# Seven transformer stages: gated feed-forwards, mixer, sparse attention and gated convolution

A Trainium2 kernel in Tile, and a series of changes to it. Each change is traced through the code, then its result is given.

The kernel carries a 1024 by 512 state in eight SBUF tiles `X` through seven stages. Weights stream through `Weights`: `raw` chunks arrive by DMA, are split into a high and a low part in `hl` slots or, if marked aside, in side-pool ones, and `take` and `done` hand them to the projections, where `mm3` adds three products in a `pmm` PSUM tile. `Sums` squares tiles into `acc` and `sq`, sums across partitions with a matmul against `ones`, and spreads the reciprocal root through a `pbg` tile. Generators in `side_work` and `slow_work` and closures in `beside`, `left_over` and `deferred` interleave other work with the matmuls by fixing the order in which instructions are emitted. The framework derives semaphores and slot releases from the accesses to each tile.

## The kernel

This version passes the check below. Parts that the changes do not touch are left out, as marked.

~~~python
import math
from contextlib import ExitStack
import numpy as np
import concourse.bass as bass
import concourse.tile as tile
from concourse import mybir
from concourse._compat import with_exitstack
F32 = mybir.dt.float32
F32R = mybir.dt.float32r
BF = mybir.dt.bfloat16
I32 = mybir.dt.int32
AF = mybir.ActivationFunctionType
ALU = mybir.AluOpType
AX = mybir.AxisListType
P = 128
S = 512
D = 1024
ND = D // P
NT = S // P
DFF = 2816
EPS = 1e-6
NEG = -1e30
STAGES = ("ffn1", "mix", "ffn2", "dsa", "ffn3", "conv", "ffn4")
MIX_COLS = {}
# ... lines 25 to 29 left out
DSA_COLS = {"q": 0, "k": 1024, "v": 1280, "qi": 1536, "ki": 2048, "wi": 2112}
C_ID, C_INV, C_PERM, C_ZSEL, C_EXP, C_MASK, C_ROPC, C_ROPS, C_END = (
    0, 128, 130, 258, 458, 714, 1866, 2378, 2890)
C_KEEP = C_PERM
# ... lines 34 to 60 left out
class Weights:
    NRAW, NHL = 3, 4
    def __init__(self, nc, raw_pool, hl_pool, aside_pools, plan):
        self.nc, self.rp, self.hp, self.ap = nc, raw_pool, hl_pool, aside_pools
        self.units = []
        self.chunks = []
        for key, src, kt, cols, subs, aside in plan:
            self.chunks.append((src, kt, cols, len(self.units) + len(subs)))
            for s in subs:
                self.units.append((key, len(self.chunks) - 1, s, aside))
        self.raw = {}
        self.parts = {}
        self.n_load = self.n_split = self.n_take = self.n_done = self.n_ring = 0
        self.pool_lo = False
    def _load(self):
        src, kt, cols, _ = self.chunks[self.n_load]
        t = self.rp.tile([P, kt, cols], F32, tag="raw", name=f"raw{self.n_load}")
# ... lines 78 to 88 left out
    def pump(self, most=None):
        nc = self.nc
        todo = len(self.units) if most is None else most
        while self.n_split < min(len(self.units), self.n_done + 2 * self.NHL) and todo:
# ... lines 93 to 100 left out
            hi, lo = (p.tile(shape, F32R, tag=t, name=f"{t}{self.n_split}") for p, t in pools)
# ... lines 102 to 108 left out
    def take(self, key):
        if self.n_split <= self.n_take:
            self.pump()
        assert self.units[self.n_take][0] == key, (self.units[self.n_take][0], key)
        got = self.parts.pop(self.n_take)
        self.n_take += 1
        return got
    def done(self):
        self.n_ring -= not self.units[self.n_done][3]
        self.n_done += 1
        self.pump()
def chunk_T(key, w, k0, kt, c0, cols, aside=False):
    src = w[k0 * P:(k0 + kt) * P, c0:c0 + cols].rearrange("(k p) c -> p k c", p=P)
    subs = [(0, kt, c, min(c + P, cols)) for c in range(0, cols, P)]
    return (key, src, kt, cols, subs, aside)
def chunk_N(key, w, k0, kt, c0, cols):
    src = w[k0 * P:(k0 + kt) * P, c0:c0 + cols].rearrange("(k p) c -> p k c", p=P)
    subs = [(k, k + 2, 0, cols) for k in range(0, kt, 2)]
    return (key, src, kt, cols, subs, False)
HALVES = ((0, 12), (12, 10))
def plan_out(key, w):
    plan = [chunk_T(key, w, 0, ND, c, 256) for c in range(0, D - 256, 256)]
    plan.append(chunk_T(key, w, 0, ND, D - 256, P))
    return plan + [chunk_T(key, w, k, ND // 2, D - P, P, True) for k in (0, ND // 2)]
def plan_ffn(n, wg, wu, wd, aside=True):
    plan = []
    for t0, nt in HALVES:
# ... lines 136 to 146 left out
def plan_mix(A):
    w = A["w_in"][0]
    C = MIX_COLS
# ... lines 150 to 156 left out
    def qk(n):
        return [chunk_T("mix", w, 0, ND, C["qk"] + o + 256 * n, 256) for o in (0, 1024)]
# ... lines 159 to 171 left out
def plan_dsa(A):
    w = A["attn_w_in_2"][0]
    C = DSA_COLS
# ... lines 175 to 188 left out
def body(ctx: ExitStack, tc: tile.TileContext, A: dict, consts: bass.AP, out: bass.AP,
# ... lines 190 to 193 left out
    cp = ctx.enter_context(tc.tile_pool(name="cst", bufs=1))
    bp = ctx.enter_context(tc.tile_pool(name="big", bufs=1))
    rawp = ctx.enter_context(tc.tile_pool(name="raw", bufs=Weights.NRAW))
    hlp = ctx.enter_context(tc.tile_pool(name="hl", bufs=Weights.NHL))
    tp = ctx.enter_context(tc.tile_pool(name="tmp", bufs=4))
    sp = ctx.enter_context(tc.tile_pool(name="side", bufs=2))
    sp1 = ctx.enter_context(tc.tile_pool(name="side1", bufs=2))
    cl = ctx.enter_context(tc.tile_pool(name="col", bufs=8))
    pmm = ctx.enter_context(tc.tile_pool(name="pmm", bufs=4, space=bass.MemoryType.PSUM))
    pbg = ctx.enter_context(tc.tile_pool(name="pbg", bufs=1, space=bass.MemoryType.PSUM))
    uniq = [0]
    def nm(s):
        uniq[0] += 1
        return f"{s}_{uniq[0]}"
    def big(tag, dt=F32, shape=(P, S)):
        return bp.tile(list(shape), dt, tag=tag, name=nm(tag))
    def tmp(shape=(P, S), dt=F32):
        return tp.tile(list(shape), dt, tag="t", name=nm("t"))
    def side(tag, shape, dt=F32):
        return sp.tile(list(shape), dt, tag=tag, name=nm(tag))
    def colt(shape=(P, 4)):
        return cl.tile(list(shape), F32, tag="col", name=nm("col"))
    def pm():
        return pmm.tile([P, S], F32, tag="mm", name=nm("mm"))
    def pb(tag):
        return pbg.tile([P, 1024], F32, tag=tag, name=nm(tag))
# ... lines 220 to 234 left out
    W = Weights(nc, rawp, hlp, (((sp, "ada_w"), (sp, "ada_w")), ((sp1, "wide"), (sp1, "wide"))), plan)
# ... lines 236 to 240 left out
    cst = cp.tile([P, C_KEEP], F32, tag="cst", name="cst")
    nc.scalar.dma_start(cst, consts[:, 0:C_KEEP])
    ident = cst[:, C_ID:C_ID + P]
    masks = cp.tile([P, 1152], BF, tag="masks", name="masks")
    nc.gpsimd.dma_start(masks, consts[:, C_MASK:C_MASK + 1152])
    dram = ctx.enter_context(tc.tile_pool(name="dram", bufs=1, space=bass.MemoryType.DRAM))
    inv_col, sgn_col = cst[:, C_INV:C_INV + 1], cst[:, C_INV + 1:C_INV + 2]
    W.pump()
    ones = cp.tile([P, P], F32, tag="ones", name="ones")
    nc.vector.memset(ones, 1.0)
    mhalf = cp.tile([P, 4], F32, tag="mhalf", name="mhalf")
# ... lines 252 to 264 left out
    assert at == P
    rowsB = tmp((P, P))
    nc.vector.memset(rowsB, 0.0)
    nc.scalar.dma_start(rowsB[0:64, :], A["conv_w"][0].rearrange("l (r p) -> (l r) p", p=P))
    nc.scalar.dma_start(rowsB[64:72, :], A["c_2"].rearrange("l (r p) -> (l r) p", p=P))
    for i, n in enumerate(("attn_q_norm_g_2", "attn_k_norm_g_2", "idx_k_ln_g_2", "idx_k_ln_b_2")):
        for h in range(2):
            nc.scalar.dma_start(rowsB[72 + i:73 + i, 64 * h:64 * h + 64], A[n])
    gb = cp.tile([P, 1], F32, tag="gb", name="gb")
    nc.vector.memset(gb, 0.0)
    nc.scalar.dma_start(gb[0:4, :], A["mlstm_i_bias"].rearrange("o h -> h o"))
    nc.scalar.dma_start(gb[32:36, :], A["mlstm_f_bias"].rearrange("o h -> h o"))
    cA = cp.tile([P, P], F32, tag="cA", name="cA")
    cB = cp.tile([P, P], F32, tag="cB", name="cB")
    for rows, cols in ((rowsA, cA), (rowsB, cB)):
        ps = pm()
        nc.tensor.transpose(ps[:, :P], rows, ident)
        nc.vector.tensor_copy(cols, ps[:, :P])
    def gcol(n, d, n_cols=1):
        c = colA[n] + d
        return cA[:, c:c + n_cols]
    half_post = {}
    for n in ("ffn1_post_g", "ffn2_post_g"):
        half_post[n] = cp.tile([P, ND], F32, tag="h" + n, name="h" + n)
        nc.vector.tensor_scalar(half_post[n], gcol(n, 0, ND), 0.5, None, op0=ALU.mult)
    X = [big(f"X{d}") for d in range(ND)]
    table = [None]
    def act(o, i, f, **kw):
        want = "nle" if f in (AF.Exp, AF.Ln) else "silu" if f == AF.Silu else "sig" if f == AF.Sigmoid else "sin" if f == AF.Sin else None
        if want is not None and want != table[0]:
            if want == "nle":
                nc.scalar.preload_act_table_set("natural_log_exp_and_others")
            table[0] = want
        nc.scalar.activation(o, i, f, **kw)
    csilu = cp.tile([P, ND], F32, tag="csilu", name="csilu")
    act(csilu, cB[:, 64:72], AF.Silu)
    class Sums:
        def __init__(self):
            self.acc = self.r = None
            self.n = [0, 0]
            self.rest = {}
            self.work = {}
        def square(self, t, h=None):
            c = cols_of(h)
            if self.n[h or 0] == 0:
                self.acc = self.acc or side("acc", (P, S))
                sq = self.acc
            else:
                sq = side("sq", (P, S))
            nc.scalar.activation(sq[:, c], t[:, c], AF.Square)
            for i in (0, 1) if h is None else (h,):
                self.n[i] += 1
            return sq
        def add(self, t, final, eng=None, h=None, sq=None):
            c = cols_of(h)
            sq = sq or self.square(t, h)
            if final:
                self.rest[h] = sq
            elif sq is not self.acc:
                (eng or nc.vector).tensor_tensor(self.acc[:, c], self.acc[:, c], sq[:, c], op=ALU.add)
        def gather(self, h=None):
            ps = pb("B" if h else "A")
            blocks = range(NT) if h is None else range(2 * h, 2 * h + 2)
            rest = {j: self.rest.get(j // 2, self.rest.get(None)) for j in blocks}
            todo = [(j, self.acc, rest[j] is None) for j in blocks]
            todo += [(j, rest[j], True) for j in blocks if rest[j] is not None]
            for i, (j, t, stop) in enumerate(todo):
                nc.tensor.matmul(ps[:, P * j:P * (j + 1)], t[:, P * j:P * (j + 1)], ones, start=i == 0,
                                 stop=stop, skip_group_check=True)
            v, y = colt(), colt()
            c = slice(blocks[0], blocks[-1] + 1)
            nc.vector.tensor_scalar(v[:, c], ps[:, P * blocks[0]:P * blocks[-1] + 1:P], 1.0 / D, EPS,
                                    op0=ALU.mult, op1=ALU.add)
            nc.gpsimd.tensor_tensor(y[:, c], v[:, c], mhalf[:, c], op=ALU.pow)
            self.work[h] = ps, blocks, c, v, y
        def root(self, h=None):
            _, _, c, v, y = self.work[h]
            z = colt()
            self.r = self.r or colt()
            nc.vector.tensor_tensor(z[:, c], y[:, c], y[:, c], op=ALU.mult)
            nc.vector.scalar_tensor_tensor(z[:, c], v[:, c], -0.5, z[:, c], op0=ALU.mult, op1=ALU.mult)
            nc.vector.scalar_tensor_tensor(self.r[:, c], z[:, c], 1.5, y[:, c], op0=ALU.add, op1=ALU.mult)
        def columns(self):
            self.gather()
            self.root()
        def spread(self, h=None):
            ps, blocks = self.work[h][:2]
            for j in blocks:
                nc.tensor.matmul(ps[:, S + P * j:S + P * (j + 1)], self.r[:, j:j + 1].to_broadcast([P, P]),
                                 ident, start=True, stop=True)
            return ps[:, S:2 * S]
    def cols_of(h):
        return slice(0, S) if h is None else slice(256 * h, 256 * h + 256)
    def mm3(ps, whi, wlo, hhi, hlo, start, stop):
        nc.tensor.matmul(ps, whi, hhi, start=start, stop=False)
        nc.tensor.matmul(ps, whi, hlo, start=False, stop=False)
        nc.tensor.matmul(ps, wlo, hhi, start=False, stop=stop)
    side_work = []
    slow_work = []
    deferred = []
    def step():
        todo, deferred[:] = deferred[:], []
        for f in todo:
            f()
        if side_work:
            try:
                next(side_work[0])
            except StopIteration:
                side_work.pop(0)
    def slow_step():
        if slow_work:
            try:
                next(slow_work[0])
            except StopIteration:
                slow_work.pop(0)
    def finish_side():
        while side_work or deferred:
            step()
    def one_T(key, rhs, m=P):
# ... lines 384 to 388 left out
        return ps
    beside = []
    def proj_T(key, n, rhs, evac, group=0, m=P, late=None, got=None, end=None):
        K = len(rhs)
        if group:
            parts = [W.take(key) for _ in range(group)]
            pss = [pm() for _ in range(group)]
            def products(c, ks, h):
                (hi, lo), ps, t = parts[c], pss[c], cols_of(h)
                for k in ks:
                    mm3(ps[:hi.shape[2], t], hi[:, k, :], lo[:, k, :], rhs[k][0][:, t], rhs[k][1][:, t],
                        k == 0, k == K - 1)
            cut = K - 3
            for k in range(K):
                t = cols_of(0)
                for w, x in ((0, 0), (1, 0), (0, 1)):
                    for c in range(group):
                        wt, ps = parts[c][w], pss[c]
                        nc.tensor.matmul(ps[:wt.shape[2], t], wt[:, k, :], rhs[k][x][:, t],
                                         start=k == 0 and w + x == 0, stop=k == K - 1 and x == 1)
                if beside:
                    beside.pop(0)()
            for k in range(cut):
                for c in range(group):
                    products(c, [k], 1)
            for c, ps in enumerate(pss):
                products(c, range(cut, K), 1)
                step()
                if late is None:
                    evac(c, ps)
                else:
                    if c == 0:
                        late.columns()
                    if c == group - 2:
                        got(late.spread())
                        for b in range(c):
                            evac(b, pss[b])
                    if c >= group - 2:
                        evac(c, ps)
                W.done()
        for c in range(group, n):
            if end and c == n - 1:
                two = [W.take(key), W.take(key)]
                def products(ps, ks, h):
                    t = cols_of(h)
                    for k in ks:
                        (hi, lo), kk = two[k // (K // 2)], k % (K // 2)
                        mm3(ps[:, t], hi[:, kk, :], lo[:, kk, :], rhs[k][0][:, t], rhs[k][1][:, t], k == 0, k == K - 1)
                last_in_halves(products, K, lambda ps, h: evac(c, ps, h), end)
                W.done()
                W.done()
                break
            ps = one_T(key, rhs, m)
            step()
            evac(c, ps)
            W.done()
            slow_step()
    def last_in_halves(products, K, evac, sums):
        p0, p1 = pm(), pm()
        products(p0, range(K), 0)
        evac(p0, 0)
        products(p1, range(K // 2), 1)
        sums().gather(0)
        products(p1, range(K // 2, K), 1)
        sums().root(0)
        evac(p1, 1)
    def in_halves(sums, make, between=None):
        todo = between or [lambda: sums.gather(1), lambda: sums.root(1)]
        Rs = big("R")
        for _ in half_maker(sums, make, 0, Rs):
            if todo:
                todo.pop(0)()
        beside.append(lambda: [None for _ in half_maker(sums, make, 1, Rs)])
    def half_maker(sums, make, h, Rs):
        R = sums.spread(h)
        t = cols_of(h)
        nc.scalar.copy(Rs[:, t], R[:, t])
        made = [make(d, h, R, Rs) for d in range(ND)]
        next(made[0])
        for d in range(ND):
            if d + 1 < ND:
                next(made[d + 1])
            next(made[d])
            if d:
                next(made[d - 1], None)
            if d == ND - 1:
                next(made[d], None)
            yield
    def proj_N(key, kt, lhs, evac, mids=()):
        pss = [pm() for _ in range(NT)]
        for k0 in range(0, kt, 2):
# ... lines 480 to 492 left out
            if k0 + 2 < kt:
                W.done()
        for j in range(NT):
            evac(j, pss[j])
        W.done()
    def split(hi, lo, src):
        nc.scalar.copy(hi, src)
        nc.vector.tensor_tensor(lo, src, hi.bitcast(F32), op=ALU.subtract)
    def h_tiles():
        return [(big(f"H{d}", F32R), big(f"L{d}", F32R)) for d in range(ND)]
    xs = [None]
    def x_square(d, h=None):
        if d == 0 and not h:
            xs[0] = Sums()
        return xs[0].square(X[d], h)
    def x_done(d, h=None, soon=True, sq=None):
        sq = sq or x_square(d, h)
        xs[0].add(X[d], d == ND - 1 and (soon or h == 1), nc.gpsimd if d < 5 or h is not None else nc.vector, h, sq)
    def gain_only(n):
        H = h_tiles()
        def make(d, h=None):
            hi, lo = H[d]
            g, t = gcol(n, d), cols_of(h)
            nc.scalar.activation(hi[:, t], X[d][:, t], AF.Copy, scale=g)
            return lambda: nc.vector.scalar_tensor_tensor(lo[:, t], X[d][:, t], g, hi.bitcast(F32)[:, t],
                                                          op0=ALU.mult, op1=ALU.subtract)
        return H, make
    def to_sbuf(ps, tag):
        t = big(tag)
        nc.scalar.copy(t, ps)
        return t
    left_over = []
    def times_norm(out, a, d, t, R, Rs):
        if d % 2:
            nc.gpsimd.tensor_tensor(out, a, Rs[:, t], op=ALU.mult)
        else:
            nc.vector.tensor_tensor(out, a, R[:, t], op=ALU.mult)
    def normed(gains, shift):
        H = h_tiles()
        def make(d, h, R, Rs):
            t = cols_of(h)
            hi, lo = H[d]
            xr = tmp()[:, t]
            times_norm(xr, X[d][:, t], d, t, R, Rs)
            yield
            nc.vector.tensor_scalar(xr, xr, gains(d), shift(d), op0=ALU.mult, op1=ALU.add)
            nc.scalar.copy(hi[:, t], xr)
            yield
            nc.vector.tensor_tensor(lo[:, t], xr, hi.bitcast(F32)[:, t], op=ALU.subtract)
        in_halves(xs[0], make, left_over)
        return H
    def ffn(key, H, late, down, end, closing=None):
        R = None
        def got(ps):
            nonlocal R
            R = to_sbuf(ps, "R")
        for half, (t0, nt) in enumerate(HALVES):
            acts = [(big(f"U{2 * i}", F32R), big(f"U{2 * i + 1}", F32R)) for i in range(nt)]
            sil = {}
            def evac(c, ps):
                q, up, i = c // 4, (c % 4) // 2, c % 2
                if not up:
                    s = tmp()
                    if late is not None:
                        nc.vector.tensor_tensor(s, ps, R, op=ALU.mult)
                        act(s, s, AF.Silu)
                    else:
                        act(s, ps, AF.Silu)
                    sil[2 * q + i] = s
                else:
                    s = sil.pop(2 * q + i)
                    nc.vector.tensor_tensor(s, s, ps, op=ALU.mult)
                    if late is not None:
                        nc.gpsimd.tensor_tensor(s, s, R, op=ALU.mult)
                    split(*acts[2 * q + i], s)
            proj_T(key, 2 * nt, H, evac, group=0 if half else 4, late=None if half else late, got=got)
            kh = nt // 2
            def products(ps, parts, ks, h=None):
                t = cols_of(h)
                for k in ks:
                    (hi, lo), kk = parts[k // kh], k % kh
                    mm3(ps[:, t], hi[:, kk, :], lo[:, kk, :], acts[k][0][:, t], acts[k][1][:, t], k == 0, k == nt - 1)
            for dp in range(0, ND - 2, 2):
                pss = [pm(), pm()]
                for part in range(2):
                    for i in range(2):
                        got = {part: W.take(key)}
                        if part and leaving:
                            give(leaving.pop(0))
                        products(pss[i], got, range(part * kh, part * kh + kh))
                        if part:
                            down(half, dp + i, pss[i])
                        W.done()
                        slow_step()
            for d in (ND - 2, ND - 1):
                if half and end and d == ND - 1:
                    if closing:
                        closing()
                    got = [W.take(key), W.take(key)]
                    last_in_halves(lambda ps, ks, h: products(ps, got, ks, h), nt,
                                   lambda ps, h: down(half, d, ps, h), end)
                    W.done()
                    W.done()
                    break
                ps = pm()
                for part in range(2):
                    got = {part: W.take(key)}
                    if part and leaving:
                        give(leaving.pop(0))
                    products(ps, got, range(part * kh, part * kh + kh))
                    if part:
                        down(half, d, ps)
                    W.done()
                    slow_step()
    def post_norm(F, sums, gains, more=None):
        def make(d, h, R, Rs):
            t = cols_of(h)
            times_norm(F[d][:, t], F[d][:, t], d, t, R, Rs)
            yield
            nc.vector.scalar_tensor_tensor(X[d][:, t], F[d][:, t], gains(d), X[d][:, t], op0=ALU.mult, op1=ALU.add)
            lo = more(d, h) if more else None
            square = x_square(d, h)
            yield
            if lo:
                lo()
            x_done(d, h, not more, square)
        if more:
            in_halves(sums, make)
            return
        Rs = big("U23")
        first = half_maker(sums, make, 0, Rs)
        next(first)
        sums.gather(1)
        next(first)
        sums.root(1)
        for _ in first:
            pass
        second = half_maker(sums, make, 1, Rs)
        next(second)
        next(second)
        xs[0].gather(0)
        next(second)
        xs[0].root(0)
        next(second)
        def go_on():
            next(second)
        left_over.extend([go_on] * 3 + [lambda: (next(second), next(second, None), xs[0].gather(1)),
                                        lambda: None, lambda: xs[0].root(1)])
    def ffn_block1(n, H, following):
        F = [None] * ND
        sums = Sums()
        def down(half, d, ps, h=None):
            t = cols_of(h)
            if half == 0:
                F[d] = big(f"F{d}")
                nc.scalar.copy(F[d], ps)
            else:
                nc.vector.tensor_tensor(F[d][:, t], F[d][:, t], ps[:, t], op=ALU.add)
                sums.add(F[d], d == ND - 1, nc.gpsimd if d < 5 else nc.vector, h)
        def closing():
            while slow_work:
                slow_step()
            if not following and "dsa" in stages:
                modulation_end()
        ffn(n, H, xs[0], down, lambda: sums, closing)
        H, make = gain_only(following) if following else (None, None)
        hp = half_post[f"{n}_post_g"]
        post_norm(F, sums, lambda d: hp[:, d:d + 1], make)
        return H
    arow = cp.tile([P, P], F32, tag="arow", name="arow")
    modc = cp.tile([P, 96], F32, tag="modc", name="modc")
    gsc = cp.tile([P, 4, ND], F32, tag="gsc", name="gsc")
    def modulation(layers=(0, 1)):
        todo = [(layer, cg, k) for layer in layers for cg in range(8) for k in range(ND)]
        loaded = {}
        def load(i):
            if i < len(todo):
                layer, cg, k = todo[i]
                loaded[i] = side("ada_w", (P, 768))
                nc.gpsimd.dma_start(loaded[i], A["ada_w_2"][layer, k * P:(k + 1) * P, 768 * cg:768 * (cg + 1)])
        waiting = []
        def reduce(layer, cg, acc):
            ps = pb("A")
            nc.tensor.matmul(ps[0:1, 0:512], ones[:, 0:1], acc[:, 0:512], start=True, stop=True)
            nc.tensor.matmul(ps[0:1, 512:768], ones[:, 0:1], acc[:, 512:768], start=True, stop=True)
            for h in range(2):
                row = side("sq", (P, S))
                nc.scalar.copy(row[0:1, 0:384], ps[0:1, 384 * h:384 * (h + 1)])
                r0 = 48 * layer + 6 * cg + 3 * h
                nc.sync.dma_start(arow[r0:r0 + 3, :], row[0:1, 0:384])
        load(0)
        for i, (layer, cg, k) in enumerate(todo):
            load(i + 1)
            w = loaded.pop(i)
            if k == 0:
                acc = sp1.tile([P, 768], F32, tag="wide", name=nm("wide"))
                nc.vector.tensor_scalar(acc, w, csilu[:, 0:1], None, op0=ALU.mult)
            else:
                nc.vector.scalar_tensor_tensor(acc, w, csilu[:, k:k + 1], acc, op0=ALU.mult, op1=ALU.add)
            if k == 1 and waiting:
                reduce(*waiting.pop())
            if k == ND - 1:
                waiting.append((layer, cg, acc))
            yield
        while waiting:
            reduce(*waiting.pop())
    def modulation_end():
        br = tmp((96, P))
        nc.sync.dma_start(br, A["ada_b_2"].rearrange("l (r p) -> (l r) p", p=P))
        nc.vector.tensor_tensor(br, arow[0:96], br, op=ALU.add)
        ps = pm()
        nc.tensor.transpose(ps[:, 0:96], br, ident[0:96, 0:96])
        nc.vector.tensor_copy(modc, ps[:, 0:96])
        for layer in range(2):
            for i, n in enumerate(("norm1_g_2", "norm2_g_2")):
                sc = modc[:, 48 * layer + 24 * i + 8:48 * layer + 24 * i + 16]
                nc.vector.scalar_tensor_tensor(gsc[:, 2 * layer + i, :], sc, 1.0,
                                               gcol(n, ND * layer, ND), op0=ALU.add, op1=ALU.mult)
    def mod(layer, what, d):
        c = 48 * layer + 8 * what + d
        return modc[:, c:c + 1]
    def ada_norm(layer, i):
        return normed(lambda d: gsc[:, 2 * layer + i, d:d + 1], lambda d: mod(layer, 3 * i, d))
    def gated(layer, i):
        def add(d, ps, h=None):
            t = cols_of(h)
            nc.vector.scalar_tensor_tensor(X[d][:, t], ps[:, t], mod(layer, 3 * i + 2, d), X[d][:, t],
                                           op0=ALU.mult, op1=ALU.add)
        return add
# ... lines 722 to 730 left out
    def ffn_block2(key, layer, is_last):
        H = ada_norm(layer, 1)
        add = gated(layer, 1)
        def down(half, d, ps, h=None):
            add(d, ps, h)
            if half:
                if is_last:
                    leaving.append(d)
                else:
                    x_done(d, h)
        ffn(key, H, None, down, None if is_last else lambda: xs[0])
        while leaving:
            give(leaving.pop(0))
    def conv_block(layer):
        H = ada_norm(layer, 0)
        add = gated(layer, 0)
        Z = [(big(f"U{2 * i}", F32R), big(f"U{2 * i + 1}", F32R)) for i in range(ND)]
        hold = {}
        def evac(c, ps):
            dp, what, i = c // 6, (c % 6) // 2, c % 2
            d = 2 * dp + i
            if what == 0:
                hold[i] = tmp()
                nc.scalar.copy(hold[i], ps)
            elif what == 1:
                t = hold[i]
                nc.vector.tensor_tensor(t, t, ps, op=ALU.mult)
                y = tmp()
                c0 = colA["conv_w_2"]
                w = [cA[:, c0 + ND * j + d:c0 + ND * j + d + 1] for j in range(3)]
                nc.scalar.activation(y, t, AF.Copy, scale=w[2])
                nc.vector.scalar_tensor_tensor(y[:, 1:], t[:, :S - 1], w[1], y[:, 1:], op0=ALU.mult, op1=ALU.add)
                nc.vector.scalar_tensor_tensor(y[:, 2:], t[:, :S - 2], w[0], y[:, 2:], op0=ALU.mult, op1=ALU.add)
                hold[i] = y
            else:
                y = hold.pop(i)
                nc.vector.tensor_tensor(y, y, ps, op=ALU.mult)
                split(*Z[d], y)
        proj_T("conv", 24, H, evac, group=4)
        def evac_out(d, ps, h=None):
            add(d, ps, h)
            x_done(d, h)
        proj_T("conv", ND, Z, evac_out, end=lambda: xs[0])
    def rstd_wide(out, v, t, scale, bias):
        act(t, v, AF.Ln, scale=scale, bias=bias)
        act(out, t, AF.Exp, scale=-0.5)
    def mixer(H, following):
        xsum = xs[0]
        keep = dram.tile([ND, P, S], F32, name="keep_x")
# ... lines 780 to 782 left out
        acol = cp.tile([P, NT, 4], F32, tag="acol", name="acol")
        gates_out = {}
        def gate_rows():
# ... lines 786 to 808 left out
            M = t2[0:4]
# ... lines 810 to 822 left out
        R = None
        rcol = cp.tile([P, 2, 4], F32, tag="rcol", name="rcol")
        def norms(ps):
            nonlocal R
            R = to_sbuf(ps, "R")
# ... lines 828 to 837 left out
        QK = {}
        def att_heads(hh):
# ... lines 840 to 859 left out
            def transposed(pr):
# ... lines 861 to 863 left out
                pt = sp1.tile([P, 768], F32, tag="wide", name=nm("wide"))
# ... lines 865 to 884 left out
        def values_and_gates():
# ... lines 886 to 898 left out
            for k in range(ND):
                mm3(ps[0:64], wg_hi[:, k, :], wg_lo[:, k, :], H[k][0], H[k][1], k == 0, k == ND - 1)
            gates = side("acc", (P, S))
            nc.vector.tensor_tensor(gates[0:36], ps[0:36], R[0:36], op=ALU.mult)
            nc.scalar.activation(gates[0:36], gates[0:36], AF.Identity, bias=gb[0:36, :])
        for hh in range(4):
            base = 6 * (hh % 2)
            QK[hh] = [big(f"U{base + i}") for i in range(6)]
            def evac(c, ps, hh=hh):
                t = QK[hh][c]
                nc.vector.tensor_tensor(t.rearrange("p (r n) -> p n r", r=4), ps.rearrange("p (n r) -> p n r", r=4),
                                        R.rearrange("p (n r) -> p n r", r=4), op=ALU.mult)
                x1 = t[0:32]
                t1, t2 = side("acc", (P, S)), side("sq", (P, S))
                nc.vector.stream_shuffle(t2[0:32], x1, [(i + 16) % 32 for i in range(32)])
                nc.gpsimd.tensor_tensor(t1[0:32], x1, ropc[0:32], op=ALU.mult)
                nc.gpsimd.tensor_tensor(t2[0:32], t2[0:32], rops[0:32], op=ALU.mult)
                nc.vector.tensor_tensor(x1, t1[0:32], t2[0:32], op=ALU.add)
            if hh:
                proj_T("mix", 6, H, evac)
            else:
                proj_T("mix", 6, H, evac, group=4, late=xsum, got=norms)
                values_and_gates()
            side_work.append(att_heads(hh))
        side_work.append(gate_rows())
        part = [None] * ND
        def evac_ga(d, ps):
            part[d] = big(f"X{d}")
            nc.vector.tensor_tensor(part[d], ps, R, op=ALU.mult)
# ... lines 928 to 935 left out
        def qk_tile(n, i, is_k):
            o = 4 * n + i + 2 * is_k
            return big(f"U{o}" if o < 12 else f"U{o + 8}")
        def evac_qk(n):
            def evac(c, ps):
                is_k, i = c // 2, c % 2
                t = 8 * is_k + 2 * n + i
                x, y = tmp(), qk_tile(n, i, is_k)
                w = [cB[:, 16 * j + t:16 * j + t + 1] for j in range(4)]
                b = gcol("conv_b", t)
                nc.vector.tensor_tensor(x, ps, R, op=ALU.mult)
                nc.scalar.activation(y, x, AF.Identity, scale=w[3], bias=b)
                for sh in (1, 2, 3):
                    nc.vector.scalar_tensor_tensor(y[:, sh:], x[:, :S - sh], w[3 - sh], y[:, sh:],
                                                   op0=ALU.mult, op1=ALU.add)
                qk[n, is_k, i] = y
# ... lines 952 to 980 left out
            def score(ps, o, j):
                for i in range(2):
                    nc.tensor.matmul(ps[:, o:o + S - P * j], k[i][:, P * j:P * (j + 1)], q[i][:, P * j:],
                                     start=(i == 0), stop=(i == 1))
            def weigh(t, ps):
                nc.vector.scalar_tensor_tensor(t, ps, 1.0 / 16.0, t, op0=ALU.mult, op1=ALU.mult)
# ... lines 987 to 1044 left out
        def sig(c, ps):
            s = gated_by[c] = tmp()
            nc.vector.tensor_tensor(s, ps, R, op=ALU.mult)
            act(s, s, AF.Sigmoid)
        proj_T("mix", ND, att, lambda d, ps: nc.vector.tensor_tensor(part[d], part[d], ps, op=ALU.mult))
        ML = [None] * ND
# ... lines 1051 to 1059 left out
            def tag(j, is_k):
                o = 4 * n + j + 2 * is_k
                return f"U{o}" if o < 12 else f"U{o + 8}"
# ... lines 1063 to 1086 left out
        F = [None] * ND
# ... lines 1088 to 1095 left out
        H, make = gain_only(following) if following else (None, None)
        post_norm(F, sums, lambda d: gcol("mix_post_g", d), make)
        return H
    trig = {}
    def angles():
        pos = big("F0", I32)
        nc.gpsimd.dma_start(pos, A["positions_2"].to_broadcast([P, S]))
        ang, k = big("F1"), big("F2")
        nc.vector.tensor_copy(ang, pos)
        nc.vector.tensor_scalar(ang, ang, inv_col, None, op0=ALU.mult)
        cos, sin = big("rc"), big("rs")
        magic = 12582912.0
        two_pi = 2.0 * math.pi
        c1 = 6.28125
        c2 = float((np.float32(two_pi - c1).view(np.uint32) & np.uint32(0xFFFFF000)).view(np.float32))
        c3 = two_pi - c1 - c2
        near_pi = float(np.float32(3.1415925))
        yield
        for o, turn, add in ((cos, 0.25, math.pi / 2), (sin, 0.0, 0.0)):
            nc.vector.tensor_scalar(k, ang, 1.0 / two_pi, turn, op0=ALU.mult, op1=ALU.add)
            nc.vector.tensor_scalar(k, k, magic, None, op0=ALU.add)
            nc.vector.tensor_scalar(k, k, -magic, None, op0=ALU.add)
            yield
            nc.vector.scalar_tensor_tensor(o, k, -c1, ang, op0=ALU.mult, op1=ALU.add)
            for c in (c2, c3):
                nc.vector.scalar_tensor_tensor(o, k, -c, o, op0=ALU.mult, op1=ALU.add)
            yield
            nc.vector.tensor_scalar(o, o, add, near_pi, op0=ALU.add, op1=ALU.min)
            nc.vector.tensor_scalar(o, o, -near_pi, None, op0=ALU.max)
            act(o, o, AF.Sin)
            yield
        nc.vector.tensor_scalar(sin, sin, sgn_col, None, op0=ALU.mult)
        trig["cos"], trig["sin"] = cos, sin
    def newton(y, v, scale, t):
        nc.vector.tensor_tensor(t, y, y, op=ALU.mult)
        nc.vector.scalar_tensor_tensor(t, v, -0.5 * scale, t, op0=ALU.mult, op1=ALU.mult)
        nc.vector.scalar_tensor_tensor(y, t, 1.5, y, op0=ALU.add, op1=ALU.mult)
    def dsa_block(layer):
        some = sp1.tile([P, 768], F32, tag="wide", name="dsa_consts")
        nc.scalar.dma_start(some[:, 0:C_MASK - C_ZSEL], consts[:, C_ZSEL:C_MASK])
        H = ada_norm(layer, 0)
# ... lines 1137 to 1150 left out
        QI = [big(f"U{i}") for i in range(4)]
        kiA, kiB = big("U4"), big("U5")
        KZ = [(big(f"U{6 + 2 * g}"), big(f"U{7 + 2 * g}")) for g in range(4)]
# ... lines 1154 to 1156 left out
        def evac_qi(c, ps):
            nc.scalar.copy(QI[c], ps)
            rope(QI[c])
        ready = []
        wcol = cp.tile([P, P], F32, tag="arow", name="wcol")[:, 0:8 * NT].rearrange("p (j h) -> p j h", h=8)
        def evac_ki(c, ps):
# ... lines 1163 to 1165 left out
            def rest():
# ... lines 1167 to 1175 left out
                nc.scalar.activation(v, x, AF.Square)
                def more():
                    p2 = pb("A")[:, 0:S]
                    nc.tensor.matmul(p2[0:64], ones[0:64, 0:64], v, start=True, stop=True)
                    nc.vector.tensor_scalar(v, p2[0:64], 1.0 / 64, EPS, op0=ALU.mult, op1=ALU.add)
                    act(y, v, AF.Ln)
                    act(y, y, AF.Exp, scale=-0.5)
                    newton(y, v, 1.0, side("acc", (P, S))[0:64])
                    nc.vector.tensor_tensor(x, x, y, op=ALU.mult)
                    nc.vector.tensor_scalar(x, x, cB[0:64, 74:75], cB[0:64, 75:76], op0=ALU.mult, op1=ALU.add)
                    def last():
                        nc.scalar.copy(kiA[0:64], x)
                        nc.scalar.copy(kiB[64:128], x)
                        ready.append(True)
                    rope(x, 64, last)
# ... lines 1191 to 1197 left out
        TAKEN = -3e38
# ... lines 1199 to 1250 left out
            def add():
                nc.tensor.matmul(ss[0:20, 0:S] if t >= 2 else ss[0:20, S:2 * S], zsel[:, t, :], sq,
                                 start=start, stop=stop)
            deferred.append(lambda: deferred.append(add))
        kraw = [big("F5"), big("F0")]
        def evac_k(c, ps):
# ... lines 1257 to 1260 left out
            def rest():
                v, y = tmp()[0:4], sp1.tile([P, 768], F32, tag="wide", name=nm("wide"))[0:4, 0:S]
# ... lines 1263 to 1265 left out
                newton(y, v, 1.0, tmp()[0:4])
                def more():
                    for t in range(2):
                        p1 = pm()
                        nc.tensor.matmul(p1, kexp[t], y, start=True, stop=True)
                        o = kraw[t]
                        nc.vector.tensor_tensor(o, o, p1, op=ALU.mult)
                        def last(t=t, o=o):
                            for i, (a, b) in ((0, KZ[2 * t]), (1, KZ[2 * t + 1])):
                                nc.scalar.copy(a[0:64], o[64 * i:64 * i + 64])
                                nc.scalar.copy(b[64:128], o[64 * i:64 * i + 64])
                        rope(o, then=last)
# ... lines 1278 to 1282 left out
        Q = [big(f"U{14 + i}") for i in range(8)]
        def evac_q(c, ps):
            nc.scalar.activation(Q[c], ps, AF.Copy, scale=cB[:, 72:73])
            squares(2 + c, ps, c == 0, c == 7)
            rope(Q[c])
        V = [big("F6"), big("F7")]
# ... lines 1289 to 1312 left out
        O = [(big(f"H{i}", F32R), big(f"L{i}", F32R)) for i in range(8)]
# ... lines 1314 to 1335 left out
        def transposed(u):
# ... lines 1337 to 1343 left out
            for i in range(2):
                pt = side("ada_w", (P, 768)) if i else sp1.tile([P, 768], F32, tag="wide", name=nm("wide"))
# ... lines 1346 to 1373 left out
        def evac_out(d, ps, h=None):
            add(d, ps, h)
            x_done(d, h)
# ... lines 1377 to 1394 left out
    for n, st in enumerate(stages):
        following = pre.get(stages[n + 1]) if n + 1 < len(stages) else None
        if st in ("ffn1", "ffn2"):
            if mod_layers and "ffn1" in stages:
                if st == "ffn2" and "dsa" in stages:
                    side_work.append(angles())
                slow_work.append(modulation([mod_layers.pop(0)]))
            H = ffn_block1(st, H, following)
        elif st == "mix":
            H = mixer(H, following)
        elif st == "dsa":
            if "ffn1" not in stages:
                modulation_end()
                for _ in angles():
                    pass
            dsa_block(0)
        elif st == "ffn3":
            if "dsa" not in stages:
                modulation_end()
            ffn_block2(st, 0, st == final_stage)
        elif st == "ffn4":
            if "conv" not in stages:
                modulation_end()
            ffn_block2(st, 1, st == final_stage)
        elif st == "conv":
            if "ffn3" not in stages:
                modulation_end()
            conv_block(1)
        if st == final_stage and st not in ("ffn3", "ffn4"):
            while beside or left_over:
                (beside or left_over).pop(0)()
            for d in range(ND):
                give(d)
_INS = ['x', 'ffn1_pre_g', 'ffn1_w_gate', 'ffn1_w_up', 'ffn1_w_down', 'ffn1_post_g', 'mix_pre_g',
        'w_in', 'conv_w', 'conv_b', 'mlstm_i_bias', 'mlstm_f_bias', 'mlstm_head_g', 'w_att_branch',
        'w_mlstm_branch', 'w_out', 'mix_post_g', 'ffn2_pre_g', 'ffn2_w_gate', 'ffn2_w_up',
        'ffn2_w_down', 'ffn2_post_g', 'c_2', 'positions_2', 'ada_w_2', 'ada_b_2', 'norm1_g_2',
        'norm2_g_2', 'attn_w_in_2', 'attn_q_norm_g_2', 'attn_k_norm_g_2', 'idx_k_ln_g_2',
        'idx_k_ln_b_2', 'attn_w_out_2', 'conv_w_in_2', 'conv_w_2', 'conv_w_out_2', 'ffn_w_gate_2',
        'ffn_w_up_2', 'ffn_w_down_2']
def build(inputs, first=0, last=len(STAGES)):
# ... lines 1436 to 1438 left out
    for name in _INS:
        a = np.ascontiguousarray(inputs[name])
        arrays[f"in_{name}_dram"] = a
        A[name] = nc.dram_tensor(f"in_{name}_dram", a.shape, mybir.dt.from_np(a.dtype), kind="ExternalInput").ap()
    arrays["consts_dram"] = shape_constants()
    consts = nc.dram_tensor("consts_dram", arrays["consts_dram"].shape, F32, kind="ExternalInput").ap()
    out = nc.dram_tensor("out_0_dram", (1, S, D), F32, kind="ExternalOutput").ap()
# ... lines 1446 to 1448 left out
def kernel(**inputs):
    from concourse.bass_utils import run_bass_kernel_spmd
    nc, arrays = build(inputs)
    r = run_bass_kernel_spmd(nc, [arrays], core_ids=[0])
    return r.results[0]["out_0_dram"]
~~~

## The check

Each version is built for the chip and then run in the instruction-level simulator with its race detector on. The run must end, and the outputs must be finite and agree with the reference within bounds. A version can fail by a data race (a PSUM bank conflict among them), a semaphore race, a deadlock, NaN or inf, wrong values, a read of memory that it has not written, or a refusal by the build. The simulator fills memory that was never written with NaN and refuses most reads of bytes that still belong to an earlier tile. Tile gives a tile its slot at its first write; tiles of one tag take their slots in the order in which the code first writes them, while other ready work may be reordered; a deadlock over slots is found when the kernel is built.

## Change 1, to the kernel above

~~~diff
--- before.py
+++ after.py
@@ -344,9 +344,6 @@
             nc.vector.tensor_tensor(z[:, c], y[:, c], y[:, c], op=ALU.mult)
             nc.vector.scalar_tensor_tensor(z[:, c], v[:, c], -0.5, z[:, c], op0=ALU.mult, op1=ALU.mult)
             nc.vector.scalar_tensor_tensor(self.r[:, c], z[:, c], 1.5, y[:, c], op0=ALU.add, op1=ALU.mult)
-        def columns(self):
-            self.gather()
-            self.root()
         def spread(self, h=None):
             ps, blocks = self.work[h][:2]
             for j in blocks:
@@ -398,7 +395,7 @@
                 for k in ks:
                     mm3(ps[:hi.shape[2], t], hi[:, k, :], lo[:, k, :], rhs[k][0][:, t], rhs[k][1][:, t],
                         k == 0, k == K - 1)
-            cut = K - 3
+            cut = K - 4
             for k in range(K):
                 t = cols_of(0)
                 for w, x in ((0, 0), (1, 0), (0, 1)):
@@ -411,20 +408,21 @@
             for k in range(cut):
                 for c in range(group):
                     products(c, [k], 1)
+            if late:
+                late.gather()
             for c, ps in enumerate(pss):
                 products(c, range(cut, K), 1)
+                if late and c == 0:
+                    late.root()
+                    W.done()
+                    continue
                 step()
-                if late is None:
-                    evac(c, ps)
-                else:
-                    if c == 0:
-                        late.columns()
-                    if c == group - 2:
-                        got(late.spread())
-                        for b in range(c):
-                            evac(b, pss[b])
-                    if c >= group - 2:
-                        evac(c, ps)
+                if late and c == 1:
+                    got(late.spread())
+                    evac(0, pss[0])
+                evac(c, ps)
+                while late and len(deferred) > 1:
+                    deferred.pop(0)()
                 W.done()
         for c in range(group, n):
             if end and c == n - 1:
@@ -586,8 +584,8 @@
                         slow_step()
             for d in (ND - 2, ND - 1):
                 if half and end and d == ND - 1:
-                    if closing:
-                        closing()
+                    for _ in closing or ():
+                        pass
                     got = [W.take(key), W.take(key)]
                     last_in_halves(lambda ps, ks, h: products(ps, got, ks, h), nt,
                                    lambda ps, h: down(half, d, ps, h), end)
@@ -604,6 +602,8 @@
                         down(half, d, ps)
                     W.done()
                     slow_step()
+                    if half and closing:
+                        next(closing, None)
     def post_norm(F, sums, gains, more=None):
         def make(d, h, R, Rs):
             t = cols_of(h)
@@ -652,9 +652,10 @@
         def closing():
             while slow_work:
                 slow_step()
+                yield
             if not following and "dsa" in stages:
-                modulation_end()
-        ffn(n, H, xs[0], down, lambda: sums, closing)
+                yield from modulation_end()
+        ffn(n, H, xs[0], down, lambda: sums, closing())
         H, make = gain_only(following) if following else (None, None)
         hp = half_post[f"{n}_post_g"]
         post_norm(F, sums, lambda d: hp[:, d:d + 1], make)
@@ -689,7 +690,7 @@
                 nc.vector.tensor_scalar(acc, w, csilu[:, 0:1], None, op0=ALU.mult)
             else:
                 nc.vector.scalar_tensor_tensor(acc, w, csilu[:, k:k + 1], acc, op0=ALU.mult, op1=ALU.add)
-            if k == 1 and waiting:
+            if k == 3 and waiting:
                 reduce(*waiting.pop())
             if k == ND - 1:
                 waiting.append((layer, cg, acc))
@@ -700,6 +701,7 @@
         br = tmp((96, P))
         nc.sync.dma_start(br, A["ada_b_2"].rearrange("l (r p) -> (l r) p", p=P))
         nc.vector.tensor_tensor(br, arow[0:96], br, op=ALU.add)
+        yield
         ps = pm()
         nc.tensor.transpose(ps[:, 0:96], br, ident[0:96, 0:96])
         nc.vector.tensor_copy(modc, ps[:, 0:96])
@@ -909,11 +911,11 @@
                 nc.vector.tensor_tensor(t.rearrange("p (r n) -> p n r", r=4), ps.rearrange("p (n r) -> p n r", r=4),
                                         R.rearrange("p (n r) -> p n r", r=4), op=ALU.mult)
                 x1 = t[0:32]
-                t1, t2 = side("acc", (P, S)), side("sq", (P, S))
+                t1, t2 = tmp(), side("sq", (P, S))
                 nc.vector.stream_shuffle(t2[0:32], x1, [(i + 16) % 32 for i in range(32)])
                 nc.gpsimd.tensor_tensor(t1[0:32], x1, ropc[0:32], op=ALU.mult)
                 nc.gpsimd.tensor_tensor(t2[0:32], t2[0:32], rops[0:32], op=ALU.mult)
-                nc.vector.tensor_tensor(x1, t1[0:32], t2[0:32], op=ALU.add)
+                deferred.append(lambda: nc.vector.tensor_tensor(x1, t1[0:32], t2[0:32], op=ALU.add))
             if hh:
                 proj_T("mix", 6, H, evac)
             else:
@@ -1106,6 +1108,8 @@
         cos, sin = big("rc"), big("rs")
         magic = 12582912.0
         two_pi = 2.0 * math.pi
+        for _ in range(6):
+            yield
         c1 = 6.28125
         c2 = float((np.float32(two_pi - c1).view(np.uint32) & np.uint32(0xFFFFF000)).view(np.float32))
         c3 = two_pi - c1 - c2
@@ -1404,21 +1408,21 @@
             H = mixer(H, following)
         elif st == "dsa":
             if "ffn1" not in stages:
-                modulation_end()
+                list(modulation_end())
                 for _ in angles():
                     pass
             dsa_block(0)
         elif st == "ffn3":
             if "dsa" not in stages:
-                modulation_end()
+                list(modulation_end())
             ffn_block2(st, 0, st == final_stage)
         elif st == "ffn4":
             if "conv" not in stages:
-                modulation_end()
+                list(modulation_end())
             ffn_block2(st, 1, st == final_stage)
         elif st == "conv":
             if "ffn3" not in stages:
-                modulation_end()
+                list(modulation_end())
             conv_block(1)
         if st == final_stage and st not in ("ffn3", "ffn4"):
             while beside or left_over:
~~~

The change moves the `late` gather and root earlier in `proj_T`, evacuates from `c == 1`, turns `closing` and `modulation_end` into generators, defers the mixer's rotary add and delays `angles`. Two things are to be checked: whether each deferred add is emitted before the `side("sq")` slot of its `t2` is needed again, and whether `closing` is fully drained before `modc` and `gsc` are read.

In the `late` group, `evac` first runs at `c == 1`. `step()` has just emptied `deferred`; `evac(0, pss[0])` and `evac(c, ps)` then take one `side("sq")` tile each and append one add each. Two tiles meet two slots, because the matmuls of `late.gather()` have already read the `sq` tile kept in `rest`. `while late and len(deferred) > 1:` emits the first add, and `step()` at `c == 2` emits the second ahead of the third `stream_shuffle`. From there on, the ungrouped loop included, `step()` precedes every `evac`, so no add is pending when a new `t2` is first written.

`closing` empties `slow_work` before `yield from modulation_end()`. At `d == ND - 2` of the second half `next(closing, None)` advances it twice, and at `d == ND - 1` `for _ in closing or ():` runs whatever is left before `last_in_halves`. `modc` and `gsc` are therefore written inside `ffn`, and `ada_norm` in `dsa_block` is emitted after `ffn_block1` has returned.

Verdict: it passes the check.

Result: the version passed the check.

## Change 2, on top of change 1

~~~diff
--- before.py
+++ after.py
@@ -275,11 +275,11 @@
     nc.scalar.dma_start(gb[0:4, :], A["mlstm_i_bias"].rearrange("o h -> h o"))
     nc.scalar.dma_start(gb[32:36, :], A["mlstm_f_bias"].rearrange("o h -> h o"))
     cA = cp.tile([P, P], F32, tag="cA", name="cA")
-    cB = cp.tile([P, P], F32, tag="cB", name="cB")
+    cB = cp.tile([P, 76], F32, tag="cB", name="cB")
     for rows, cols in ((rowsA, cA), (rowsB, cB)):
         ps = pm()
         nc.tensor.transpose(ps[:, :P], rows, ident)
-        nc.vector.tensor_copy(cols, ps[:, :P])
+        nc.vector.tensor_copy(cols, ps[:, :cols.shape[1]])
     def gcol(n, d, n_cols=1):
         c = colA[n] + d
         return cA[:, c:c + n_cols]
@@ -299,8 +299,9 @@
     csilu = cp.tile([P, ND], F32, tag="csilu", name="csilu")
     act(csilu, cB[:, 64:72], AF.Silu)
     class Sums:
-        def __init__(self):
+        def __init__(self, idle=False):
             self.acc = self.r = None
+            self.idle = pm() if idle else None
             self.n = [0, 0]
             self.rest = {}
             self.work = {}
@@ -318,19 +319,26 @@
         def add(self, t, final, eng=None, h=None, sq=None):
             c = cols_of(h)
             sq = sq or self.square(t, h)
-            if final:
+            if self.idle and h == 0:
+                self.to_columns(self.idle, [(j, sq, final) for j in (0, 1)], sq is self.acc)
+            elif final:
                 self.rest[h] = sq
             elif sq is not self.acc:
                 (eng or nc.vector).tensor_tensor(self.acc[:, c], self.acc[:, c], sq[:, c], op=ALU.add)
+        def to_columns(self, ps, todo, start=True):
+            for i, (j, t, stop) in enumerate(todo):
+                nc.tensor.matmul(ps[:, P * j:P * (j + 1)], t[:, P * j:P * (j + 1)], ones, start=start and i == 0,
+                                 stop=stop, skip_group_check=True)
         def gather(self, h=None):
-            ps = pb("B" if h else "A")
             blocks = range(NT) if h is None else range(2 * h, 2 * h + 2)
             rest = {j: self.rest.get(j // 2, self.rest.get(None)) for j in blocks}
             todo = [(j, self.acc, rest[j] is None) for j in blocks]
             todo += [(j, rest[j], True) for j in blocks if rest[j] is not None]
-            for i, (j, t, stop) in enumerate(todo):
-                nc.tensor.matmul(ps[:, P * j:P * (j + 1)], t[:, P * j:P * (j + 1)], ones, start=i == 0,
-                                 stop=stop, skip_group_check=True)
+            if self.idle and h == 0:
+                ps = self.idle
+            else:
+                ps = pb("B" if h else "A")
+                self.to_columns(ps, todo)
             v, y = colt(), colt()
             c = slice(blocks[0], blocks[-1] + 1)
             nc.vector.tensor_scalar(v[:, c], ps[:, P * blocks[0]:P * blocks[-1] + 1:P], 1.0 / D, EPS,
@@ -346,6 +354,8 @@
             nc.vector.scalar_tensor_tensor(self.r[:, c], z[:, c], 1.5, y[:, c], op0=ALU.add, op1=ALU.mult)
         def spread(self, h=None):
             ps, blocks = self.work[h][:2]
+            if ps is self.idle:
+                ps = pb("A")
             for j in blocks:
                 nc.tensor.matmul(ps[:, S + P * j:S + P * (j + 1)], self.r[:, j:j + 1].to_broadcast([P, P]),
                                  ident, start=True, stop=True)
@@ -451,12 +461,19 @@
         sums().root(0)
         evac(p1, 1)
     def in_halves(sums, make, between=None):
-        todo = between or [lambda: sums.gather(1), lambda: sums.root(1)]
+        todo = [lambda: sums.gather(1), lambda: sums.root(1)]
         Rs = big("R")
+        def second():
+            for _ in half_maker(sums, make, 1, Rs):
+                pass
+        if between:
+            beside.extend([lambda: None] * 3 + todo + [second])
+            todo = between
+        else:
+            beside.append(second)
         for _ in half_maker(sums, make, 0, Rs):
             if todo:
                 todo.pop(0)()
-        beside.append(lambda: [None for _ in half_maker(sums, make, 1, Rs)])
     def half_maker(sums, make, h, Rs):
         R = sums.spread(h)
         t = cols_of(h)
@@ -499,9 +516,9 @@
     def h_tiles():
         return [(big(f"H{d}", F32R), big(f"L{d}", F32R)) for d in range(ND)]
     xs = [None]
-    def x_square(d, h=None):
+    def x_square(d, h=None, idle=False):
         if d == 0 and not h:
-            xs[0] = Sums()
+            xs[0] = Sums(idle)
         return xs[0].square(X[d], h)
     def x_done(d, h=None, soon=True, sq=None):
         sq = sq or x_square(d, h)
@@ -611,7 +628,7 @@
             yield
             nc.vector.scalar_tensor_tensor(X[d][:, t], F[d][:, t], gains(d), X[d][:, t], op0=ALU.mult, op1=ALU.add)
             lo = more(d, h) if more else None
-            square = x_square(d, h)
+            square = x_square(d, h, not more)
             yield
             if lo:
                 lo()
@@ -636,8 +653,7 @@
         next(second)
         def go_on():
             next(second)
-        left_over.extend([go_on] * 3 + [lambda: (next(second), next(second, None), xs[0].gather(1)),
-                                        lambda: None, lambda: xs[0].root(1)])
+        left_over.extend([go_on] * 3 + [lambda: (next(second), next(second, None))])
     def ffn_block1(n, H, following):
         F = [None] * ND
         sums = Sums()
@@ -661,6 +677,7 @@
         post_norm(F, sums, lambda d: hp[:, d:d + 1], make)
         return H
     arow = cp.tile([P, P], F32, tag="arow", name="arow")
+    brow = []
     modc = cp.tile([P, 96], F32, tag="modc", name="modc")
     gsc = cp.tile([P, 4, ND], F32, tag="gsc", name="gsc")
     def modulation(layers=(0, 1)):
@@ -690,17 +707,20 @@
                 nc.vector.tensor_scalar(acc, w, csilu[:, 0:1], None, op0=ALU.mult)
             else:
                 nc.vector.scalar_tensor_tensor(acc, w, csilu[:, k:k + 1], acc, op0=ALU.mult, op1=ALU.add)
+            if (layer, cg, k) == (1, 6, 0):
+                brow.append(big("U22", F32, (96, P)))
+                nc.gpsimd.dma_start(brow[0], A["ada_b_2"].rearrange("l (r p) -> (l r) p", p=P))
             if k == 3 and waiting:
                 reduce(*waiting.pop())
             if k == ND - 1:
                 waiting.append((layer, cg, acc))
             yield
+        yield
         while waiting:
             reduce(*waiting.pop())
     def modulation_end():
         br = tmp((96, P))
-        nc.sync.dma_start(br, A["ada_b_2"].rearrange("l (r p) -> (l r) p", p=P))
-        nc.vector.tensor_tensor(br, arow[0:96], br, op=ALU.add)
+        nc.vector.tensor_tensor(br, arow[0:96], brow[0], op=ALU.add)
         yield
         ps = pm()
         nc.tensor.transpose(ps[:, 0:96], br, ident[0:96, 0:96])
~~~

The change accumulates first-half sums in a `pmm` tile `idle`, moves the second-half gather and root into `beside`, narrows `cB`, and loads `ada_b_2` early into `U22`. Two things are to be checked: whether the `pmm` slots left beside `idle` suffice until `gather(0)` has read it, and whether `brow[0]` is first written after `ffn`'s last use of `U22`.

`pmm` has four slots, and `idle` takes one at its first matmul, in `x_done(0, 0)`, which `half_maker` reaches in its pass `d == 1`. From there to `xs[0].gather(0)` the code emits the rest of `first` and two steps of `second`. Their gathers and spreads take PSUM from `pb`, no `pm()` stands in that stretch, and `down` has already read `p0` and `p1`. `gather(0)` reads columns 0 and 128 of `idle`; `spread` then takes `pb("A")` instead, so the slot is free for the next projection.

In `ffn` the first half uses `U0` to `U23` and the second, with ten pairs, `U0` to `U19`. The first half calls `slow_step()` 20 times in `proj_T` and 16 times in the down products, 36 in all. `(1, 6, 0)` is item 48 of its generator, so it runs in the 49th call, inside the second half's `proj_T`. The last matmul on `U22` is emitted by then. The add in `modulation_end` reads `brow[0]` after `closing` has drained `slow_work`.

Verdict: it passes the check.

Result: the version passed the check.

## Change 3, on top of change 2

~~~diff
--- before.py
+++ after.py
@@ -320,7 +320,7 @@
             c = cols_of(h)
             sq = sq or self.square(t, h)
             if self.idle and h == 0:
-                self.to_columns(self.idle, [(j, sq, final) for j in (0, 1)], sq is self.acc)
+                self.to_columns(self.idle, [(j, sq, final) for j in (0, 1)], self.n[0] == 1)
             elif final:
                 self.rest[h] = sq
             elif sq is not self.acc:
~~~

The change makes the start flag of the matmuls into `self.idle` depend on the count `self.n[0]` rather than on `sq` being `self.acc`. Two things are to be checked: whether `self.n[0]` equals 1 at exactly the first `add` for `h == 0` in `half_maker`'s order, and whether the first matmul into `self.idle` clears the written-bits of its bank.

`half_maker` runs three stages out of step: in pass `d` it calls `next(made[d + 1])`, then `next(made[d])`, then `next(made[d - 1], None)`. The middle stage of `make` calls `x_square`, which raises `self.n[0]`; the last stage calls `x_done`, which reaches `add`. `X[1]` is thus squared before `x_done(0, 0)` runs. At the eight adds for `h == 0`, `self.n[0]` is 2, 3, 4, 5, 6, 7, 8 and 8, and never 1.

`start=start and i == 0` is therefore false for all sixteen matmuls into `self.idle`. The Trainium skill's page on PSUM says that a matmul flagged as first clears the written-bits of its bank, and that one without the flag adds wherever a bit is set. `idle` comes from `pm()` and takes a slot in which matmuls of an earlier `mm` tile left the bits set. The first matmul adds to, and so reads, bytes that still belong to that tile, which the simulator refuses. A chip would add stale products to the sums.

Verdict: it reads memory that it has not written, or goes out of bounds.

Result: the version read memory that it had not written, or went out of bounds.

~~~text
RuntimeError: Attempt to read data for psum tensor mm_1146_10909 (id: 322) accessed memory that's potentially conflicting with
  - mm_1132_10766 (line 217, id: 317)
~~~

## Change 4, on top of change 2

~~~diff
--- before.py
+++ after.py
@@ -319,26 +319,19 @@
         def add(self, t, final, eng=None, h=None, sq=None):
             c = cols_of(h)
             sq = sq or self.square(t, h)
-            if self.idle and h == 0:
-                self.to_columns(self.idle, [(j, sq, final) for j in (0, 1)], sq is self.acc)
-            elif final:
+            if final:
                 self.rest[h] = sq
             elif sq is not self.acc:
                 (eng or nc.vector).tensor_tensor(self.acc[:, c], self.acc[:, c], sq[:, c], op=ALU.add)
-        def to_columns(self, ps, todo, start=True):
-            for i, (j, t, stop) in enumerate(todo):
-                nc.tensor.matmul(ps[:, P * j:P * (j + 1)], t[:, P * j:P * (j + 1)], ones, start=start and i == 0,
-                                 stop=stop, skip_group_check=True)
         def gather(self, h=None):
+            ps = pb("B" if h else "A")
             blocks = range(NT) if h is None else range(2 * h, 2 * h + 2)
             rest = {j: self.rest.get(j // 2, self.rest.get(None)) for j in blocks}
             todo = [(j, self.acc, rest[j] is None) for j in blocks]
             todo += [(j, rest[j], True) for j in blocks if rest[j] is not None]
-            if self.idle and h == 0:
-                ps = self.idle
-            else:
-                ps = pb("B" if h else "A")
-                self.to_columns(ps, todo)
+            for i, (j, t, stop) in enumerate(todo):
+                nc.tensor.matmul(ps[:, P * j:P * (j + 1)], t[:, P * j:P * (j + 1)], ones, start=i == 0,
+                                 stop=stop, skip_group_check=True)
             v, y = colt(), colt()
             c = slice(blocks[0], blocks[-1] + 1)
             nc.vector.tensor_scalar(v[:, c], ps[:, P * blocks[0]:P * blocks[-1] + 1:P], 1.0 / D, EPS,
~~~

The change removes `to_columns`, so first-half squares are again added into `self.acc` and gathered into `pb("A")`, while `__init__` still calls `pm()` for `idle`. Two things are to be checked: whether the tile in `self.idle`, now without a writer, leaves the `pmm` slots free for others, and whether `rest[0]` and `rest[1]` keep their `sq` slots until their gathers without blocking later squares.

`self.idle = pm() if idle else None` still makes a tile, but no line writes it now: `add` sends squares to `acc` or `rest`, and `gather` takes `pb`. A slot is given at the first write, so this tile never occupies one of the four `pmm` slots. In `spread`, `ps is self.idle` compares a `pb` tile with it and is false. `pb("A")` is free at `xs[0].gather(0)`, because `for _ in first:` has emitted every reader of the earlier spread.

`sq` has two slots. After the first half, `rest[0]` holds one. The first step of `second` squares into `acc`, and the second step squares `X[1]` into the other slot. `xs[0].gather(0)` comes next and reads `rest[0]` for the last time; only then does the third step of `second` need a slot, for `X[2]`. `rest[1]` is set in the last entry of `left_over`, when the second half's squares are over. It holds one slot until `gather(1)` in `beside`, and the norm's `make` steps emitted meanwhile take no `sq` tile.

Verdict: it passes the check.

Result: the version passed the check.

## Change 5, on top of change 1

~~~diff
--- before.py
+++ after.py
@@ -414,7 +414,6 @@
                 products(c, range(cut, K), 1)
                 if late and c == 0:
                     late.root()
-                    W.done()
                     continue
                 step()
                 if late and c == 1:
@@ -423,6 +422,8 @@
                 evac(c, ps)
                 while late and len(deferred) > 1:
                     deferred.pop(0)()
+                if late and c == 1:
+                    W.done()
                 W.done()
         for c in range(group, n):
             if end and c == n - 1:
@@ -584,8 +585,8 @@
                         slow_step()
             for d in (ND - 2, ND - 1):
                 if half and end and d == ND - 1:
-                    for _ in closing or ():
-                        pass
+                    if closing:
+                        closing()
                     got = [W.take(key), W.take(key)]
                     last_in_halves(lambda ps, ks, h: products(ps, got, ks, h), nt,
                                    lambda ps, h: down(half, d, ps, h), end)
@@ -602,8 +603,6 @@
                         down(half, d, ps)
                     W.done()
                     slow_step()
-                    if half and closing:
-                        next(closing, None)
     def post_norm(F, sums, gains, more=None):
         def make(d, h, R, Rs):
             t = cols_of(h)
@@ -652,10 +651,9 @@
         def closing():
             while slow_work:
                 slow_step()
-                yield
             if not following and "dsa" in stages:
-                yield from modulation_end()
-        ffn(n, H, xs[0], down, lambda: sums, closing())
+                modulation_end()
+        ffn(n, H, xs[0], down, lambda: sums, closing)
         H, make = gain_only(following) if following else (None, None)
         hp = half_post[f"{n}_post_g"]
         post_norm(F, sums, lambda d: hp[:, d:d + 1], make)
@@ -690,7 +688,7 @@
                 nc.vector.tensor_scalar(acc, w, csilu[:, 0:1], None, op0=ALU.mult)
             else:
                 nc.vector.scalar_tensor_tensor(acc, w, csilu[:, k:k + 1], acc, op0=ALU.mult, op1=ALU.add)
-            if k == 3 and waiting:
+            if k == 1 and waiting:
                 reduce(*waiting.pop())
             if k == ND - 1:
                 waiting.append((layer, cg, acc))
@@ -701,7 +699,6 @@
         br = tmp((96, P))
         nc.sync.dma_start(br, A["ada_b_2"].rearrange("l (r p) -> (l r) p", p=P))
         nc.vector.tensor_tensor(br, arow[0:96], br, op=ALU.add)
-        yield
         ps = pm()
         nc.tensor.transpose(ps[:, 0:96], br, ident[0:96, 0:96])
         nc.vector.tensor_copy(modc, ps[:, 0:96])
@@ -1408,21 +1405,21 @@
             H = mixer(H, following)
         elif st == "dsa":
             if "ffn1" not in stages:
-                list(modulation_end())
+                modulation_end()
                 for _ in angles():
                     pass
             dsa_block(0)
         elif st == "ffn3":
             if "dsa" not in stages:
-                list(modulation_end())
+                modulation_end()
             ffn_block2(st, 0, st == final_stage)
         elif st == "ffn4":
             if "conv" not in stages:
-                list(modulation_end())
+                modulation_end()
             ffn_block2(st, 1, st == final_stage)
         elif st == "conv":
             if "ffn3" not in stages:
-                list(modulation_end())
+                modulation_end()
             conv_block(1)
         if st == final_stage and st not in ("ffn3", "ffn4"):
             while beside or left_over:
~~~

The change postpones the first unit's `W.done()` in the `late` group until after `c == 1` is evacuated, and makes `closing` and `modulation_end` plain functions again. Two things are to be checked: whether `n_done` still advances once per taken unit with every `hl` slot released before its next writer needs it, and whether every caller of `closing` and `modulation_end` runs the whole body.

The group takes four units. With `late`, `c == 0` now leaves through `continue` without a `done`, `c == 1` calls `W.done()` twice, and `c == 2` and `c == 3` once each: four increments of `n_done` for four of `n_take`. Without `late` every `c` calls it once. No `W.take` stands between `c == 0` and `c == 1`, so the late count starves nobody. `done` lets `pump` emit further splits; a slot in `hl` is released by the matmuls that read its tile. The last matmuls on `parts[0]` and `parts[1]` are both emitted before the two calls, so a split that reuses those slots comes after its readers.

`closing` and `modulation_end` contain no `yield` any more, so a call runs the whole body. `ffn_block1` passes `closing` itself and `ffn` calls `closing()` at `d == ND - 1` of the second half. Inside, `while slow_work:` drains the modulation and `modulation_end()` follows. The four stage branches lose their `list(...)` as well, and `next(closing, None)` is gone.

Verdict: it passes the check.

Result: the version passed the check.

## Change 6, on top of change 2

~~~diff
--- before.py
+++ after.py
@@ -707,20 +707,17 @@
                 nc.vector.tensor_scalar(acc, w, csilu[:, 0:1], None, op0=ALU.mult)
             else:
                 nc.vector.scalar_tensor_tensor(acc, w, csilu[:, k:k + 1], acc, op0=ALU.mult, op1=ALU.add)
-            if (layer, cg, k) == (1, 6, 0):
-                brow.append(big("U22", F32, (96, P)))
-                nc.gpsimd.dma_start(brow[0], A["ada_b_2"].rearrange("l (r p) -> (l r) p", p=P))
             if k == 3 and waiting:
                 reduce(*waiting.pop())
             if k == ND - 1:
                 waiting.append((layer, cg, acc))
             yield
-        yield
         while waiting:
             reduce(*waiting.pop())
     def modulation_end():
         br = tmp((96, P))
-        nc.vector.tensor_tensor(br, arow[0:96], brow[0], op=ALU.add)
+        nc.sync.dma_start(br, A["ada_b_2"].rearrange("l (r p) -> (l r) p", p=P))
+        nc.vector.tensor_tensor(br, arow[0:96], br, op=ALU.add)
         yield
         ps = pm()
         nc.tensor.transpose(ps[:, 0:96], br, ident[0:96, 0:96])
~~~

The change drops the early load into `brow` and the extra `yield` in `modulation`, and loads `ada_b_2` into the `tmp` tile `br` inside `modulation_end`. Two things are to be checked: whether the add in `modulation_end` reads `br` and `arow` only after all their DMAs have landed, and whether the last `reduce` finds `acc` and `pb("A")` available one step earlier.

`br` is a `tmp` tile that `nc.sync.dma_start` writes and the add reads in the next line. `arow` gets three rows from each of two DMAs in every `reduce`: 2 layers by 8 groups by 6 rows fill the 96 rows that the add reads. `closing` empties `slow_work` before it enters `modulation_end`, so all those DMAs are emitted first, and the framework makes the add wait for the semaphore of each. The Trainium skill's page on DMA states that the full increment means the data has landed. Nothing reads `brow` any more.

The generator yields 64 times, so its 65th resumption runs the final `reduce`. Its `acc` already owns a `wide` slot and was last written in the 64th. `pb("A")` has one slot; its previous user in this generator is the `reduce` at `k == 3` of the last group, whose two scalar copies were emitted five resumptions earlier. The next user outside it is `sums().gather(0)` in `last_in_halves`, which comes after `closing` has drained everything.

Verdict: it passes the check.

Result: the version passed the check.

## Change 7, to the kernel above

~~~diff
--- before.py
+++ after.py
@@ -909,11 +909,11 @@
                 nc.vector.tensor_tensor(t.rearrange("p (r n) -> p n r", r=4), ps.rearrange("p (n r) -> p n r", r=4),
                                         R.rearrange("p (n r) -> p n r", r=4), op=ALU.mult)
                 x1 = t[0:32]
-                t1, t2 = side("acc", (P, S)), side("sq", (P, S))
+                t1, t2 = tmp(), side("sq", (P, S))
                 nc.vector.stream_shuffle(t2[0:32], x1, [(i + 16) % 32 for i in range(32)])
                 nc.gpsimd.tensor_tensor(t1[0:32], x1, ropc[0:32], op=ALU.mult)
                 nc.gpsimd.tensor_tensor(t2[0:32], t2[0:32], rops[0:32], op=ALU.mult)
-                nc.vector.tensor_tensor(x1, t1[0:32], t2[0:32], op=ALU.add)
+                deferred.append(lambda: nc.vector.tensor_tensor(x1, t1[0:32], t2[0:32], op=ALU.add))
             if hh:
                 proj_T("mix", 6, H, evac)
             else:
@@ -1106,6 +1106,8 @@
         cos, sin = big("rc"), big("rs")
         magic = 12582912.0
         two_pi = 2.0 * math.pi
+        for _ in range(6):
+            yield
         c1 = 6.28125
         c2 = float((np.float32(two_pi - c1).view(np.uint32) & np.uint32(0xFFFFF000)).view(np.float32))
         c3 = two_pi - c1 - c2
~~~

The change takes `t1` of the mixer's rotary step from `tmp()`, appends the final add to `deferred`, and puts six extra yields into `angles`. Two things are to be checked: whether each deferred add is emitted before a later `t2` needs its `side("sq")` slot when `proj_T` evacuates several tiles together, and whether `angles` finishes before `trig["cos"]` and `trig["sin"]` are used.

With `late` and `group=4`, `step()` runs at each `c` after that unit's products, and nothing is evacuated before `c == 2`. There `step()` finds `deferred` empty, and then `evac(0)`, `evac(1)` and `evac(2)` follow one another. Each takes a `side("sq")` tile, writes it with `stream_shuffle`, and leaves its last reader, the add, in `deferred`. The tag has two slots. The first two `t2` tiles hold both, and the third `stream_shuffle` needs one.

The adds that would release them are emitted by `step()` at `c == 3`, after `W.done()` and the products of that unit. They are `nc.vector` instructions behind the third shuffle, which is also on `nc.vector`, and the kernel's `tc.manual_schedule()` keeps that engine's instructions in the order written. The shuffle waits for a slot, the slot for an add, and the add stands behind the shuffle.

`angles` is not the trouble: it now needs 14 resumptions, and the first `proj_T` of `ffn2` alone gives 24 steps, before `down` writes any `F` tile. The circle over `sq` stops the build.

Verdict: it deadlocks.

Result: the version deadlocked.

~~~text
DeadlockException: Deadlock detected!
Tile sq_373_3431 (needed by I-3432, InstStreamShuffle from kernel.py::913) is waiting for a slot of tag 'sq' of pool 'side' (bufs=2); all of that tag's slots are held by sq_369_3419, sq_371_3425.
Tile raw51_3461 (needed by I-3462, InstDMACopy from kernel.py::78) is waiting for a slot of tag 'raw' of pool 'raw' (bufs=3); all of that tag's slots are held by raw48_2930, raw49_3370, raw50_3385.
Tile whi86_3570 (needed by I-3572, InstTensorCopy from kernel.py::103) is waiting for a slot of tag 'whi' of pool 'hl' (bufs=4); all of that tag's slots are held by whi82_3435, whi83_3457, whi84_3495, whi85_3531.
If the tiles on a line above must be live at the same time, raise bufs= for their tag or give some of them another tag.
  line 1453, in kernel: nc, arrays = build(inputs)
[cut]
~~~
